# A change to a kernel

A Trainium2 kernel in Tile. Each change is traced through the code before it is run; then its result is given, and at the end why.

## The inputs

From the reference program:

~~~python
D_MODEL = 1024
BATCH = 1
SEQ = 1024
DEPTH = 1
MEM_LEN = 256
EPS = 1e-6
GM_WIDTH = D_MODEL
GM_CHUNK = 128
GM_GROUP_CH = 128
GM_GROUPS = GM_WIDTH // GM_GROUP_CH
S5_WIDTH = D_MODEL // 2
S5_GROUP_CH = 16
S5_GROUPS = S5_WIDTH // S5_GROUP_CH
S5_STATE = 64
CA_HEADS = 4
CA_HEAD_DIM = D_MODEL // CA_HEADS
FFN_HIDDEN = ((8 * D_MODEL + 3 * 256 - 1) // (3 * 256)) * 256
IN_COLS = 2 * GM_WIDTH + S5_WIDTH + 2 * D_MODEL
SPLIT_POINTS = (2 * GM_WIDTH, 2 * GM_WIDTH + S5_WIDTH, 2 * GM_WIDTH + S5_WIDTH + D_MODEL)
kernel_name = 'hybrid_gmlp_s5_memxattn_block'
~~~

The reference program's inputs, by name, type and shape:

~~~text
x: float32 [1, 1024, 1024]
mem: float32 [1, 256, 1024]
g_mix_pre: float32 [1, 1024]
w_in: float32 [1, 1024, 4608]
gm_ln_g: float32 [1, 1024]
gm_ln_b: float32 [1, 1024]
gm_w_s: float32 [1, 8, 128, 128]
gm_b_s: float32 [1, 8, 128]
s5_lam_re: float32 [1, 32, 64]
s5_lam_im: float32 [1, 32, 64]
s5_log_step: float32 [1, 32]
s5_b_re: float32 [1, 32, 64, 16]
s5_b_im: float32 [1, 32, 64, 16]
s5_c_re: float32 [1, 32, 16, 64]
s5_c_im: float32 [1, 32, 16, 64]
s5_d: float32 [1, 32, 16]
s5_w_glu: float32 [1, 512, 512]
w_br_gm: float32 [1, 1024, 1024]
w_br_s5: float32 [1, 512, 1024]
w_mix_out: float32 [1, 1024, 1024]
g_mix_post: float32 [1, 1024]
g_ca_pre: float32 [1, 1024]
g_mem: float32 [1, 1024]
ca_w_q: float32 [1, 1024, 1024]
ca_w_kv: float32 [1, 1024, 2048]
ca_w_o: float32 [1, 1024, 1024]
g_ca_post: float32 [1, 1024]
g_ffn_pre: float32 [1, 1024]
ffn_w_gu: float32 [1, 1024, 5632]
ffn_w_down: float32 [1, 2816, 1024]
g_ffn_post: float32 [1, 1024]
~~~

## The kernel

This version passes the check below. Parts that the changes do not touch are left out, as marked.

~~~python
import math
from contextlib import ExitStack
import concourse.bass as bass
import concourse.tile as tile
from concourse import mybir
from concourse._compat import with_exitstack
from concourse.masks import make_identity
F = mybir.dt.float32
R = mybir.dt.float32r
BF = mybir.dt.bfloat16
I32 = mybir.dt.int32
AF = mybir.ActivationFunctionType
ALU = mybir.AluOpType
AX = mybir.AxisListType
P = 128
D = 1024
SEQ = 1024
MEM = 256
EPS = 1e-6
NG = 32
NST = 64
CH = 16
HID = 2816
NACT = 38
NWS = 8
NRAW = 3
LOOK = 3
NTAIL = 6
SIDES = ("A11", "S1", "S2", "S4", "A12", "S3", "A22")
MAGIC = 12582912.0
class Builder:
    def __init__(self, ctx, tc, ins):
        self.tc, self.nc, self.ins = tc, tc.nc, ins
        self.cp = ctx.enter_context(tc.tile_pool(name="cp", bufs=1))
        self.act = ctx.enter_context(tc.tile_pool(name="act", bufs=NACT))
        self.wr = ctx.enter_context(tc.tile_pool(name="wr", bufs=NRAW))
        self.ws = ctx.enter_context(tc.tile_pool(name="ws", bufs=NWS))
        self.pp = ctx.enter_context(tc.tile_pool(name="pp", bufs=8, space=bass.MemoryType.PSUM))
        self.dr = ctx.enter_context(tc.tile_pool(name="dr", bufs=1, space=bass.MemoryType.DRAM))
        self.jk = ctx.enter_context(tc.tile_pool(name="jk", bufs=2))
        self.stp = ctx.enter_context(tc.tile_pool(name="stp", bufs=8))
# ... lines 42 to 47 left out
    def slot(self, dt=F):
        return self.act.tile([P, 1024], dt, name="act", tag="act")
    def bank(self):
        return self.pp.tile([P, 512], F, name="ps", tag="ps")
    def bg(self, gen, delay=1):
        self.queue.append([self.now + delay, gen])
    def sub(self):
        self.now += 1
        for q in list(self.queue):
            if q[0] <= self.now:
                n = next(q[1], None)
                if n is None:
                    self.queue.remove(q)
                else:
                    q[0] = self.now + n
        self.pump()
    def drain(self):
        while self.queue:
            self.sub()
    def pump(self, n=1):
        while n and self.nsp < len(self.plan) and self.live < NWS - 1 and self.nsp < self.cur + LOOK:
            self.split()
            n -= 1
    def load(self):
        while self.nd < len(self.plan) and self.nd < self.nsp + NRAW:
            src, shape = self.plan[self.nd][1:]
            t = self.wr.tile([P, 1024], F, name="wr", tag="wr")
            v = t if len(shape) == 1 else t.rearrange("p (k c) -> p k c", k=shape[0])
            self.nc.sync.dma_start(v, src)
            self.raws[self.nd] = t
            self.nd += 1
    def split(self):
        self.load()
        t = self.raws.pop(self.nsp)
        hi = self.ws.tile([P, 1024], R, name="ws", tag="ws")
        lo = self.ws.tile([P, 1024], R, name="ws", tag="ws")
        self.nc.scalar.copy(hi, t)
        self.nc.vector.tensor_tensor(out=lo, in0=t, in1=hi.bitcast(F), op=ALU.subtract)
        shape = self.plan[self.nsp][2]
        if len(shape) == 2:
# ... lines 88 to 92 left out
    def get(self, key):
        assert self.plan[self.cur][0] == key, (self.plan[self.cur][0], key)
        while self.nsp <= self.cur:
            assert self.live < NWS - 1
            self.split()
        self.cur += 1
        return self.pairs.pop(self.cur - 1)
    def rel(self):
        self.live -= 2
    def rsqrt_ops(self, y, v, t):
        yield lambda: self.ts(y.bitcast(I32), v.bitcast(I32), -0.5, ALU.mult, 1597463007.0, ALU.add)
        for _ in range(3):
            yield lambda: self.stt(t, y, -0.5, y, ALU.mult, ALU.mult)
            yield lambda: self.tt(t, t, v, ALU.mult)
            yield lambda: self.stt(y, t, 1.5, y, ALU.add, ALU.mult)
    def tt(self, out, a, b, op):
        self.nc.vector.tensor_tensor(out=out, in0=a, in1=b, op=op)
    def stt(self, out, a, s, b, op0, op1):
        self.nc.vector.scalar_tensor_tensor(out=out, in0=a, scalar=s, in1=b, op0=op0, op1=op1)
    def ts(self, out, a, s1, op0, s2=None, op1=None):
        if s2 is None:
            self.nc.vector.tensor_scalar(out=out, in0=a, scalar1=s1, scalar2=None, op0=op0)
        else:
            self.nc.vector.tensor_scalar(out=out, in0=a, scalar1=s1, scalar2=s2, op0=op0, op1=op1)
    def round(self, out, x, f):
        self.ts(out, x, f, ALU.mult, MAGIC, ALU.add)
        self.ts(out, out, -MAGIC, ALU.add)
    def vexp(self, o, x, k, r, i):
# ... lines 121 to 128 left out
        self.round(r, k, 0.5)
        self.tt(k, k, r, ALU.subtract)
        for e in (r, k):
            self.ts(i, e, 127.0, ALU.add, 8388608.0, ALU.mult)
            self.tt(o, o, i.bitcast(F), ALU.mult)
    def vsincos(self, s, c, x, k, r, z, t):
# ... lines 135 to 156 left out
        self.tt(c, c, t, ALU.mult)
        self.tt(c, c, r, ALU.subtract)
        self.tt(s, s, t, ALU.mult)
        self.tt(s, s, k, ALU.add)
# ... lines 161 to 174 left out
    def s5_params_a(self):
# ... lines 176 to 186 left out
        self.dT = self.cp.tile([CH, NG], F, name="dT", tag="dT")
# ... lines 188 to 208 left out
        for lo, n in ((1, 1), (2, 2), (4, 4)):
# ... lines 210 to 213 left out
            self.tt(tmp[:, 0:n], sI, bI, ALU.mult)
            self.tt(oR, oR, tmp[:, 0:n], ALU.subtract)
            self.tt(oI, sR, bI, ALU.mult)
            self.tt(tmp[:, 0:n], sI, bR, ALU.mult)
# ... lines 218 to 231 left out
        self.tt(v, nr, li, ALU.mult)
        self.tt(u, u, v, ALU.subtract)
        self.tt(coI, u, den, ALU.mult)
        self.al, self.be = c(17), c(18)
# ... lines 236 to 244 left out
    def norm1(self, cs, sn, a, b):
        self.tt(a, cs, cs, ALU.mult)
        self.tt(b, sn, sn, ALU.mult)
        self.tt(a, a, b, ALU.add)
        self.ts(a, a, -0.5, ALU.mult, 1.5, ALU.add)
        self.tt(cs, cs, a, ALU.mult)
        self.tt(sn, sn, a, ALU.mult)
    def s5_params_b(self):
# ... lines 253 to 269 left out
        for q in range(10):
            yield 1 if q < 4 else 2
            if q:
                self.tt(a, cs, cs, ALU.mult)
                self.tt(b, sn, sn, ALU.mult)
                self.stt(sn, cs, 2.0, sn, ALU.mult, ALU.mult)
                self.tt(cs, a, b, ALU.subtract)
                self.norm1(cs, sn, a, b)
            if q < 3:
# ... lines 279 to 285 left out
            self.tt(tmp[:, 0:n], sI, bI, ALU.mult)
            self.tt(oR, oR, tmp[:, 0:n], ALU.subtract)
            self.tt(oI, sR, bI, ALU.mult)
            self.tt(tmp[:, 0:n], sI, bR, ALU.mult)
# ... lines 290 to 316 left out
    def s5_params_d(self):
# ... lines 318 to 335 left out
        self.tt(wv, bI, al, ALU.mult)
        self.tt(x2, x2, wv, ALU.subtract)
        self.s5bc = None
        self.tz = self.slot()
# ... lines 340 to 343 left out
    def s5_a(self, b):
        g = slice(4 * b, 4 * b + 4)
        S = self.s5s[b] = {}
# ... lines 347 to 366 left out
        self.tt(wv, y1, fQ, ALU.mult)
        self.tt(c2, c2, wv, ALU.subtract)
        yield 1
    def s5_b(self, b):
# ... lines 371 to 405 left out
    def s5_c(self, b):
# ... lines 407 to 415 left out
        self.tt(wv, lI, hI, ALU.mult)
        self.tt(cv, cv, wv, ALU.subtract)
        yield 2
        self.tt(sv, lR, hI, ALU.mult)
# ... lines 420 to 443 left out
    def s5_d(self, b):
        nc, S = self.nc, self.s5s.pop(b)
        uu, cc = S["u"], S["cc"]
        py = self.bank()
# ... lines 448 to 460 left out
    def mm(self, ps, a, b, start, stop, more=False):
        self.nc.tensor.matmul(ps, a, b, start=start, stop=stop, skip_group_check=more)
    def mm3(self, ps, a, b, first, last, more=False):
        self.mm(ps, a[0], b[0], first, False, more)
        self.mm(ps, a[0], b[1], False, False, more)
        self.mm(ps, a[1], b[0], False, last, more)
    def put(self, dst, src):
        self.nc.scalar.copy(dst[0], src)
        self.nc.vector.tensor_tensor(out=dst[1], in0=src, in1=dst[0].bitcast(F), op=ALU.subtract)
    def put_scaled(self, dst, src, col):
        self.nc.scalar.mul(dst[0], src, col)
        self.stt(dst[1], src, col, dst[0].bitcast(F), ALU.mult, ALU.subtract)
    def pair(self):
        return self.slot(R), self.slot(R)
    def tblock(self, ps, w, c, xs, n=8, every=2):
        for k in range(n):
            self.mm3(ps, (w[0][:, k, c:c + 128], w[1][:, k, c:c + 128]), xs(k), k == 0, k == n - 1)
            if k % every == every - 1:
                self.sub()
    def nblock(self, pss, w, k0, xs, last):
        for t, ps in enumerate(pss):
            for kk in range(2):
                self.mm3(ps, xs(k0 + kk, t), (w[0][:, kk], w[1][:, kk]), k0 + kk == 0, last and kk == 1)
            self.sub()
    def rms_ops(self, st, n):
        v, y, t = st[:, 8:8 + n], st[:, 16:16 + n], st[:, 24:24 + n]
        yield lambda: self.ts(v, st[:, 0:n], 1.0 / D, ALU.mult, EPS, ALU.add)
        yield from self.rsqrt_ops(y, v, t)
    def rms(self, st, n):
        for f in self.rms_ops(st, n):
            f()
        return st[:, 16:16 + n]
    def rms_slow(self, st, n, k=4):
        for j, f in enumerate(self.rms_ops(st, n)):
            f()
            if j % k == k - 1:
                yield 1
    def newst(self):
        return self.stp.tile([P, 64], F, name="st", tag="st")
    def square(self, src, col, n=1024):
        j = self.jk.tile([P, 1024], BF, name="jk", tag="jk", bufs=1)
        self.nc.scalar.activation(out=j[:, 0:n], in_=src, func=AF.Square, accum_out=col)
    def bcast(self, src):
        t = self.slot()
        self.nc.sync.dma_start(t, src.partition_broadcast(P))
        return t
    def turn(self, xs, gi, dst, ks=range(8)):
        for k in ks:
            ps = self.bank()
            for t, x in enumerate(xs):
                self.nc.tensor.transpose(ps[:, t * 128:t * 128 + 128], x[:, k * 128:k * 128 + 128], self.ident)
            self.put_scaled(dst(k), ps[:, 0:128 * len(xs)], self.gc[:, gi * 8 + k:gi * 8 + k + 1])
            yield 1
    def halves(self):
        return [[None] * 4, [None] * 4]
    def hv(self, tt, half, k, new=False):
        if tt[half][k // 2] is None:
            assert new
            tt[half][k // 2] = self.pair()
        o = (k % 2) * 512
        return tuple(x[:, o:o + 512] for x in tt[half][k // 2])
    def consts(self):
        nc, i = self.nc, self.ins
        self.ident = self.cp.tile([P, P], F, name="ident", tag="ident")
        make_identity(nc, self.ident)
        g = self.cp.tile([32, P], F, name="grow", tag="grow")
        for j, n in enumerate(("g_mix_pre", "g_ca_pre", "g_ffn_pre", "g_mem")):
            nc.sync.dma_start(g[8 * j:8 * j + 8], i[n][0].rearrange("(k p) -> k p", p=P))
        self.gc = self.cp.tile([P, 32], F, name="gc", tag="gc")
        ps = self.bank()
        nc.tensor.transpose(ps[:, 0:32], g, self.ident[0:32, 0:32])
        nc.vector.tensor_copy(self.gc, ps[:, 0:32])
    def make_plan(self):
        i, pl = self.ins, self.plan
        T = lambda key, w, c, n=128: pl.append((key, w[:, c:c + n].rearrange("(k p) c -> p k c", p=P), (w.shape[0] // P, n)))
        N = lambda key, w, c, kp: pl.append((key, w[256 * kp:256 * kp + 256, c:c + 512].rearrange("(k p) c -> p k c", p=P), (2, 512)))
# ... lines 537 to 569 left out
    def start(self):
        nc, i = self.nc, self.ins
        mem, x = i["mem"][0], i["x"][0]
        self.kvd = self.dr.tile([4, P, 1024], F, name="kvd", tag="kvd")
# ... lines 574 to 596 left out
        def xgen():
# ... lines 598 to 612 left out
            self.s5_load()
            self.bg(self.s5_gen(), 5)
        self.bg(xgen())
        for c in range(2):
            ks = self.slot()
# ... lines 618 to 637 left out
    def s5_gen(self):
# ... lines 639 to 664 left out
        for q in range(4):
            y = self.yq.pop(q)
            self.yT.append(self.pair())
            for jh in range(2):
# ... lines 669 to 694 left out
    def gates(self):
        nc = self.nc
        self.gd = {n: self.dr.tile([8, P, 1024], F, name=n + "d", tag=n + "d") for n in ("ga", "gb", "mb")}
# ... lines 698 to 709 left out
    def u_block(self, m):
        w = self.get(("u", m))
        u = self.us[m] = self.slot()
        for half in range(2):
            ps = self.bank()
            self.tblock(ps, w, 0, self.hs(half))
            self.nc.scalar.activation(out=u[:, half * 512:half * 512 + 512], in_=ps, func=AF.Gelu_apprx_tanh)
            if half:
                self.rel()
    def s5_out(self):
# ... lines 720 to 745 left out
        def lg(m):
            gb[m] = self.slot()
            nc.sync.dma_start(gb[m], self.gd["gb"][m])
        lg(0)
        late = None
        for m in range(8):
            if m < 7:
                lg(m + 1)
            if m % 2 == 0:
                w = self.get(("bs", m // 2))
            g = gb.pop(m)
            for half in range(2):
                o = slice(half * 512, half * 512 + 512)
# ... lines 759 to 767 left out
    def tmp(self):
        return self.jk.tile([P, 512], F, name="tm", tag="tm")
    def v_phase(self):
# ... lines 771 to 775 left out
        def ln(half):
# ... lines 777 to 780 left out
            for t in range(4):
                j = self.jk.tile([P, 1024], BF, name="jk", tag="jk", bufs=1)
# ... lines 783 to 796 left out
        for cb in range(2):
            ws = []
            for half in range(2):
# ... lines 800 to 810 left out
                if cb:
                    self.bg(ln(half))
        w = self.slot()
        nc.sync.dma_start(w.rearrange("p (g s) -> p g s", g=8), i["gm_w_s"][0].rearrange("g t s -> t g s"))
# ... lines 815 to 817 left out
        def wturn():
            for h in range(2):
                ps = self.bank()
                for g in range(4):
                    o = (4 * h + g) * 128
                    nc.tensor.transpose(ps[:, g * 128:g * 128 + 128], w[:, o:o + 128], self.ident)
                nc.scalar.copy(self.wt[:, h * 512:h * 512 + 512], ps)
                yield 1
        self.bg(wturn(), 9)
    def gm_phase(self):
        nc, i = self.nc, self.ins
        bs = self.bcast(i["gm_b_s"][0].rearrange("g t -> (g t)"))
        self.ygm = [None] * 8
        def gates(gs):
            for g in gs:
                yield from gate(g)
        def gate(g):
            y = self.pair()
            u, v = self.us.pop(g), self.vg[g]
            self.vg[g] = None
            for half in range(2):
# ... lines 839 to 851 left out
        for m in range(2, 8):
            self.u_block(m)
            if m >= 4:
                self.bg(gates({4: (0, 1), 5: (2, 3), 6: (4, 5), 7: (6,)}[m]))
        self.hT = None
        self.drain()
        for _ in gate(7):
            pass
    def merge(self):
        nc = self.nc
        ld = {}
        def lg(m):
            ld[m] = (self.slot(), self.slot())
            nc.sync.dma_start(ld[m][0], self.gd["ga"][m])
            nc.sync.dma_start(ld[m][1], self.gd["mb"][m])
        lg(0)
        self.mg = self.halves()
        for m in range(8):
            if m < 7:
                lg(m + 1)
            w = self.get(("a", m))
            g, b = ld.pop(m)
            for half in range(2):
                o = slice(half * 512, half * 512 + 512)
# ... lines 876 to 883 left out
    def proj(self, key, src, resid, gpost, spill, gi, sink=None):
# ... lines 885 to 913 left out
        for half in range(2):
            st = self.newst()
            if None in src[half]:
                self.drain()
            os_ = [self.slot() for _ in range(4)]
            xr = [self.slot() for _ in range(4)]
            for t in range(4):
                nc.sync.dma_start(xr[t], resid[4 * half + t])
            for cb in range(2):
                if sink and half and cb:
                    self.bg(self.f_preps())
                pss = [self.bank() for _ in range(4)]
                for kp in range(4):
                    w = self.get((key, half, cb, kp))
                    self.nblock(pss, w, 2 * kp, lambda k, t: tuple(s[:, t * 128:t * 128 + 128] for s in self.hv(src, half, k)), kp == 3)
                    self.rel()
                for t, ps in enumerate(pss):
                    self.square(ps, st[:, 40 + 4 * cb + t:41 + 4 * cb + t], 512)
                    nc.vector.tensor_copy(os_[t][:, cb * 512:cb * 512 + 512], ps)
            src[half] = None
            self.bg(chain(half, st, os_, xr))
        return dst
    def attention(self, hc):
        nc = self.nc
        kvs = [self.pair() for _ in range(4)]
        def lkv():
            for n in range(4):
                t = self.slot()
                nc.sync.dma_start(t, self.kvd[n])
                yield 6
                self.put(kvs[n], t)
        self.bg(lkv(), 12)
        kT = lambda h, dc: tuple(s[:, ((2 * h + dc) % 4) * 256:((2 * h + dc) % 4) * 256 + 256] for s in kvs[h // 2])
        vv = lambda mc, c: tuple(s[:, c * 128:c * 128 + 128] for s in kvs[2 + mc])
        q, o = self.halves(), self.halves()
        def qblock(half, m):
            w = self.get(("q", half, m))
            ps = self.bank()
            self.tblock(ps, w, 0, lambda k: self.hv(hc, half, k))
            self.put(self.hv(q, half, m, True), ps)
            self.rel()
        def head(half, h):
            e = self.slot()
            st = self.newst()
            ev = e.rearrange("p (t m) -> p t m", t=4)
            for b in range(2):
                ps = self.bank()
                for t in range(2):
                    for dc in range(2):
                        qq = self.hv(q, half, 2 * h + dc)
                        c = (2 * b + t) * 128
                        self.mm3(ps[:, t * 256:t * 256 + 256], tuple(s[:, c:c + 128] for s in qq), kT(h, dc), dc == 0, dc == 1)
                mx = st[:, 2 * b:2 * b + 2]
                nc.vector.tensor_reduce(out=mx, in_=ps.rearrange("p (t m) -> p t m", t=2), axis=AX.X, op=ALU.max)
                self.ts(mx, mx, -1.0 / 16, ALU.mult)
                for t in range(2):
                    k = 2 * b + t
                    nc.scalar.activation(out=ev[:, k], in_=ps[:, t * 256:t * 256 + 256], func=AF.Exp, scale=1.0 / 16,
                                         bias=st[:, k:k + 1], accum_out=st[:, 8 + k:9 + k])
                yield 1
            q[half][h] = None
            nc.vector.reciprocal(st[:, 16:20], st[:, 8:12])
            self.tt(ev, ev, st[:, 16:20].unsqueeze(2).to_broadcast([P, 4, 256]), ALU.mult)
            yield 3
            p = self.pair()
            for mc in range(2):
                ps = self.bank()
                for t in range(4):
                    c = t * 256 + mc * 128
                    nc.tensor.transpose(ps[:, t * 128:t * 128 + 128], e[:, c:c + 128], self.ident)
                self.put(tuple(s[:, mc * 512:mc * 512 + 512] for s in p), ps)
                yield 1
            yield 1
            for db in range(2):
                ps = self.bank()
                for mc in range(2):
                    self.mm3(ps, vv(mc, 2 * h + db), tuple(s[:, mc * 512:mc * 512 + 512] for s in p), mc == 0, mc == 1)
                self.put(self.hv(o, half, 2 * h + db, True), ps)
                yield 1
        def heads(half):
            def two(h):
                yield from head(half, h)
                yield from head(half, h + 2)
            self.bg(two(0))
            self.bg(two(1), 6)
        for m in range(8):
            qblock(0, m)
        heads(0)
        for m in range(8):
            qblock(1, m)
        self.drain()
        hc[0] = hc[1] = None
        heads(1)
        return o
    def fx(self, name, k, new=False):
        tt = self.fxs.setdefault(name, [None, None])
        if tt[k // 2] is None:
            assert new
            tt[k // 2] = self.pair()
        o = (k % 2) * 512
        return tuple(x[:, o:o + 512] for x in tt[k // 2])
    def f_sink(self, half, os_):
        nc = self.nc
        f = self.ff
        f[half] = [self.slot() for _ in range(4)]
        v = lambda h, k: f[h][k // 2][:, (k % 2) * 512:(k % 2) * 512 + 512]
        names = (("11", "21"), ("12", "22"))[half]
        for k in range(8):
            ps = self.bank()
            for t, x in enumerate(os_):
                nc.tensor.transpose(ps[:, t * 128:t * 128 + 128], x[:, k * 128:k * 128 + 128], self.ident)
            nc.scalar.mul(v(half, k), ps, self.gc[:, 16 + k:17 + k])
            if names[k // 4] != "12":
                self.put(self.fx(names[k // 4], k % 4, True), v(half, k))
            yield 1
        os_.clear()
        if half == 0:
            return
        yield 2
        for k in range(4):
            b11, b21, b12, b22 = v(0, k), v(0, k + 4), v(1, k), v(1, k + 4)
            self.tt(b11, b12, b11, ALU.subtract)
            self.tt(b12, b22, b12, ALU.subtract)
            self.tt(b22, b22, b11, ALU.subtract)
            self.tt(b21, b21, b22, ALU.subtract)
            yield 2
            for n, b in (("T1", b11), ("T3", b12), ("T2", b22), ("T4", b21)):
                self.put(self.fx(n, k, True), b)
                yield 1
            if k % 2:
                for h in range(2):
                    f[h][k // 2] = f[h][k // 2 + 2] = None
    def f_raw(self, kind, m):
        gu = self.ins["ffn_w_gu"][0]
        ld = lambda t, c: self.nc.sync.dma_start(t.rearrange("p (k c) -> p k c", k=8),
                                                 gu[:, c:c + 128].rearrange("(k p) c -> p k c", p=P))
        g, u = self.wr.tile([P, 1024], F, name="wr", tag="wr"), None
        ld(g, m * 128)
        if kind != "first":
            u = self.slot()
            ld(u, HID + m * 128)
        return g, u
    def f_prep(self, kind, raw):
        g, u = raw
        g0, g1 = g[:, 0:512], g[:, 512:1024]
        def op(src):
            while self.live >= NWS:
                yield 1
            t = self.ws.tile([P, 1024], R, name="ws", tag="ws")
            self.live += 1
            self.put((t[:, 0:512], t[:, 512:1024]), src)
            self.ops.append(t)
            yield 1
        if kind == "first":
            yield from op(g0)
            yield from op(g1)
            return
        u0, u1 = u[:, 0:512], u[:, 512:1024]
        s, d = self.tmp(), self.tmp()
        self.tt(d, u0, u1, ALU.add)
        if kind == "all":
            yield from op(g0)
            yield from op(d)
            self.tt(s, d, g0, ALU.subtract)
            yield from op(s)
            yield from op(g1)
        else:
            self.tt(s, d, g0, ALU.subtract)
            yield from op(s)
            yield from op(d)
        self.tt(d, g0, u0, ALU.subtract)
        yield from op(d)
        self.tt(s, g1, s, ALU.subtract)
        yield from op(s)
        yield from op(u1)
    def f_preps(self):
        while self.nd < len(self.plan):
            yield 1
        raw = self.f_raw(*self.todo[0])
        while self.nsp < len(self.plan):
            yield 1
        for j, (kind, m) in enumerate(self.todo):
            while kind != "first" and self.ff[1][3] is not None:
                yield 1
            nxt = self.f_raw(*self.todo[j + 1]) if j + 1 < len(self.todo) else None
            yield 1
            yield from self.f_prep(kind, raw)
            raw = nxt
    def ffn(self, out):
        nc = self.nc
        nm = HID // P
        np_ = nm // 2
        actd = self.dr.tile([7 * np_, P, 512], F, name="actd", tag="actd")
        at = lambda side, j: actd[SIDES.index(side) * np_ + j]
        late = []
        def store(*new):
            while late:
                nc.scalar.dma_start(*late.pop(0))
            late.extend(new)
        def sides(e, o, z, j):
            h0, h1 = slice(0, 512), slice(512, 1024)
            self.tt(z[:, h0], e[:, h1], o[:, h1], ALU.add)
            self.tt(z[:, h1], z[:, h0], e[:, h0], ALU.subtract)
            self.tt(e[:, h1], e[:, h0], e[:, h1], ALU.subtract)
            self.tt(e[:, h0], o[:, h0], z[:, h1], ALU.subtract)
            return (at("S1", j), z[:, h0]), (at("S2", j), z[:, h1]), (at("S3", j), e[:, h1]), (at("S4", j), e[:, h0])
        def prod(ps, name, first, drop):
            while not self.ops:
                self.sub()
            w = self.ops.pop(0)
            for k in range(4):
                self.mm3(ps, (w[:, k * 128:k * 128 + 128], w[:, 512 + k * 128:640 + k * 128]), self.fx(name, k),
                         first and k == 0, k == 3, not first)
                if k == 2:
                    self.sub()
            self.live -= 1
            if drop:
                del self.fxs[name]
            self.sub()
        even = []
        def first(m):
            b, c = self.bank(), self.bank()
            t = self.slot()
            prod(b, "11", True, False)
            nc.scalar.copy(t[:, 0:512], b)
            prod(c, "21", True, False)
            self.tt(t[:, 512:1024], c, t[:, 0:512], ALU.add)
            nc.scalar.activation(out=t[:, 512:1024], in_=t[:, 512:1024], func=AF.Silu)
            store((self.pd[m], t))
        def block(kind, m):
            end = m == nm - 1
            b, d = self.bank(), self.bank()
            if kind == "all":
                e = self.bank()
                o, z = self.slot(), self.slot()
                o0, o1, z0, sa = o[:, 0:512], o[:, 512:1024], z[:, 0:512], o[:, 0:512]
                prod(b, "11", True, end)
                nc.scalar.copy(o0, b)
                prod(d, "T1", True, end)
                nc.scalar.copy(o1, d)
                prod(b, "T2", False, end)
                nc.scalar.copy(z0, b)
                prod(e, "21", True, end)
                self.tt(o0, e, o0, ALU.add)
                nc.scalar.activation(out=o0, in_=o0, func=AF.Silu)
            else:
                if end:
                    del self.fxs["11"], self.fxs["21"]
                o, z = self.oz[m]
                o0, o1, z0, sa = o[:, 0:512], o[:, 512:1024], z[:, 0:512], z[:, 512:1024]
                prod(b, "T2", True, end)
                self.tt(z0, b, o0, ALU.add)
                prod(d, "T1", True, end)
                self.tt(o1, d, o0, ALU.add)
            prod(b, "T3", False, end)
            self.tt(o1, b, o1, ALU.add)
            prod(d, "22", False, end)
            self.tt(z0, d, z0, ALU.add)
            nc.scalar.activation(out=z0, in_=z0, func=AF.Silu)
            prod(b, "T4", False, end)
            if kind != "all":
                self.tt(o0, b, o0, ALU.add)
                self.tt(o0, o0, sa, ALU.mult)
            else:
                self.tt(o0, b, sa, ALU.mult)
            self.tt(o1, o1, z0, ALU.mult)
            j = m // 2
            if m % 2 == 0:
                even.append(o)
                store((at("A11", j), o0))
            else:
                store()
                store((at("A12", j), o0), (at("A22", j), o1), *sides(even.pop(), o, z, j))
        ops = []
        for j, (kind, m) in enumerate(self.todo):
            if kind == "first":
                first(m)
                continue
            while self.ff[1][3] is not None:
                self.sub()
            if m == nm - 1:
                self.bg(self.d_prep(actd, ops), 8)
            for k, n in self.todo[j:j + 2]:
                if k == "rest" and n not in self.oz:
                    o, z = self.oz[n] = self.slot(), self.slot()
                    nc.sync.dma_start(o[:, 0:512], self.pd[n][:, 0:512])
                    nc.sync.dma_start(z[:, 512:1024], self.pd[n][:, 512:1024])
            block(kind, m)
        self.fxs = None
        store()
        self.down(ops, out)
    def d_prep(self, actd, ops):
        nc = self.nc
        np_ = HID // P // 2
        dn = self.ins["ffn_w_down"][0]
        wd, al = {}, []
        n = len(SIDES) * np_
        h = slice(0, 512), slice(512, 1024)
        A, S = ALU.add, ALU.subtract
        def lw(s):
            p, k = divmod(s, np_)
            q = {0: (0, 0), 1: (0, 1), 2: (1, 1), 4: (1, 0)}.get(p)
            if q is None:
                return
            m = 2 * k + q[0]
            if m not in wd:
                wd[m] = self.slot()
            nc.sync.dma_start(wd[m][:, h[q[1]]], dn[m * P:m * P + P, h[q[1]]])
        def la(s):
            t = self.wr.tile([P, 1024], F, name="wr", tag="wr")
            al.append(t)
            c = min(2, n - s)
            nc.sync.dma_start(t[:, 0:c * 512].rearrange("p (m c) -> p m c", m=c), actd[s:s + c].rearrange("m p c -> p m c"))
        ahead = 6
        def sums():
            for first, f in ((np_ - 2, lambda: self.tt(a[:, h[0]], a[:, h[1]], a[:, h[0]], S)),
                             (2 * np_ - 2, lambda: self.tt(a[:, h[0]], b[:, h[1]], a[:, h[0]], S)),
                             (3 * np_, lambda: self.tt(a[:, h[1]], b[:, h[1]], a[:, h[1]], S)),
                             (4 * np_ + 1, lambda: self.tt(b[:, h[0]], b[:, h[0]], a[:, h[0]], S))):
                for k in range(np_):
                    a, b = wd[2 * k], wd.get(2 * k + 1)
                    yield first + k, f
            a = b = None
            yield n, None
        todo = sums()
        nxt = None
        for s in range(ahead):
            if s < 4 and s % 2 == 0:
                la(s)
            lw(s)
        for s in range(n):
            p, k = divmod(s, np_)
            end = s >= n - NTAIL
            while (len(ops) >= NTAIL) if end else (self.live > NWS - 2 or len(ops) >= 3):
                yield 1
            m, o = ((0, 0), (0, 0), (0, 0), (1, 1), (1, 0), (0, 1), (1, 0))[p]
            src = wd[2 * k + m][:, h[o]]
            if end:
                t, w = self.slot(R), self.slot(R)
            else:
                t, w = (self.ws.tile([P, 1024], R, name="ws", tag="ws") for _ in range(2))
                self.live += 2
            x = al[0][:, h[s % 2]]
            nc.scalar.copy(w[:, h[0]], src)
            nc.scalar.copy(t[:, h[0]], x)
            if s >= np_ - 2:
                nxt = nxt or next(todo)
                while nxt[0] <= s:
                    nxt[1]()
                    nxt = next(todo)
            self.tt(w[:, h[1]], src, w[:, h[0]].bitcast(F), S)
            self.tt(t[:, h[1]], x, t[:, h[0]].bitcast(F), S)
            ops.append((t, w))
            if s % 2:
                al.pop(0)
            if s + ahead < n:
                lw(s + ahead)
            if s % 2 == 0 and s + 4 < n:
                la(s + 4)
            t = w = x = src = None
            if p == 6:
                wd[2 * k] = wd[2 * k + 1] = None
            yield 1
    def down(self, ops, out):
        nc = self.nc
        np_ = HID // P // 2
        h = slice(0, 512), slice(512, 1024)
        A = ALU.add
        X, Y = ([self.bank() for _ in range(4)] for _ in range(2))
        xr = [None] * 8
        def take():
            while not ops:
                self.sub()
            return ops.pop(0)
        def mm(ps, op, t, first, last, more):
            a, w = op
            self.mm3(ps, (a[:, t * 128:t * 128 + 128], a[:, 512 + t * 128:640 + t * 128]), (w[:, h[0]], w[:, h[1]]), first, last, more)
        def run(ps, first, n=np_, then=None):
            for k in range(n):
                op = take()
                for t in range(4):
                    mm(ps[t], op, t, first and k == 0, k == np_ - 1, not first)
                    if then and k == np_ - 1:
                        then(t)
                    if t % 2:
                        self.sub()
                self.live -= 2
                op = None
        def quarters():
            s = self.slot(), self.slot()
            return [s[t // 2][:, h[t % 2]] for t in range(4)]
        def each(*fs, wait=1):
            for t in range(4):
                for f in fs:
                    f(t)
                    yield wait
        def lx(ts_):
            for t in ts_:
                xr[t] = self.slot()
                nc.sync.dma_start(xr[t], self.x2d[t])
        def finish(os_, st):
            yield from each(lambda t: self.tt(os_[t][:, h[0]], Y[t], p1[t], A))
            for t in range(4):
                self.square(os_[t], st[:, t:t + 1])
                yield 1
            yield from self.rms_slow(st, 4)
            r = st[:, 16:20]
            for t in range(4):
                self.stt(os_[t], os_[t], r[:, t:t + 1], gB, ALU.mult, ALU.mult)
                yield 1
                self.tt(os_[t], os_[t], xr[t], A)
                nc.gpsimd.dma_start(out[t * P:t * P + P], os_[t])
                xr[t] = os_[t] = None
                yield 2
            lx(range(4, 8))
        run(X, True)
        p1 = quarters()
        self.bg(each(lambda t: nc.scalar.copy(p1[t], X[t])))
        run(Y, True)
        p5 = quarters()
        self.bg(each(lambda t: nc.scalar.copy(p5[t], Y[t])))
        run(X, False)
        u2 = quarters()
        self.bg(each(lambda t: nc.scalar.copy(u2[t], X[t])))
        os_ = [self.slot() for _ in range(4)]
        run(Y, False, then=lambda t: nc.scalar.copy(os_[t][:, h[1]], Y[t]))
        self.bg(each(lambda t: self.tt(os_[t][:, h[1]], os_[t][:, h[1]], u2[t], A)))
        gB = self.bcast(self.ins["g_ffn_post"][0])
        lx(range(4))
        run(Y, True)
        u2 = None
        self.bg(finish(os_, self.newst()))
        os_ = None
        u3 = quarters()
        run(X, False, then=lambda t: nc.scalar.copy(u3[t], X[t]))
        st = self.newst()
        def mid():
            yield from each(lambda t: self.tt(p5[t], u3[t], p5[t], A),
                            lambda t: self.square(p5[t], st[:, 40 + t:41 + t], 512))
            self.ts(st[:, 40:44], st[:, 40:44], EPS * D, A)
            yield from each(lambda t: self.tt(p5[t], p5[t], gB[:, h[1]], ALU.mult))
        self.bg(mid())
        p1 = None
        run(X, False, np_ - NTAIL)
        o = quarters()
        tail = [take() for _ in range(NTAIL)]
        pend = None
        for t in range(4):
            for j, op in enumerate(tail):
                mm(X[t], op, t, False, j == NTAIL - 1, True)
                if j % 2:
                    self.sub()
                if j == 1 and pend:
                    pend()
            q, b = st[:, 44 + t:45 + t], st[:, 40 + t:41 + t]
            self.square(X[t], q, 512)
            self.tt(o[t], X[t], gB[:, h[0]], ALU.mult)
            v, z, r, w = (st[:, 4 * t + j:4 * t + j + 1] for j in range(4))
            self.ts(v, q, b, A, 1.0 / D, ALU.mult)
            self.ts(z, q, b, A, -0.5 / D, ALU.mult)
            self.ts(r.bitcast(I32), v.bitcast(I32), -0.5, ALU.mult, 1597463007.0, A)
            for _ in range(3):
                self.stt(w, r, z, r, ALU.mult, ALU.mult)
                self.stt(r, w, 1.5, r, A, ALU.mult)
            def pend(t=t, r=r):
                x = xr[4 + t]
                y = out[(4 + t) * P:(4 + t) * P + P]
                for q, c in ((o[t], h[0]), (p5[t], h[1])):
                    self.stt(q, q, r, x[:, c], ALU.mult, A)
                    nc.sync.dma_start(y[:, c], q)
        self.drain()
        pend()
    def go(self, out):
# ... lines 1387 to 1389 left out
        self.x1d = self.dr.tile([8, P, 1024], F, name="x1d", tag="x1d")
        self.x2d = self.dr.tile([8, P, 1024], F, name="x2d", tag="x2d")
# ... lines 1392 to 1407 left out
        self.pd = self.dr.tile([nm, P, 1024], F, name="pd", tag="pd")
# ... lines 1409 to 1411 left out
def block_kernel(ctx, tc, *aps):
    ins = dict(zip(_INS, aps))
    with tc.manual_schedule():
        Builder(ctx, tc, ins).go(aps[len(_INS)][0])
_INS = ['x', 'mem', 'g_mix_pre', 'w_in', 'gm_ln_g', 'gm_ln_b', 'gm_w_s', 'gm_b_s',
# ... lines 1417 to 1420 left out
_OUTS = [((1, 1024, 1024), 'float32')]
def kernel(**inputs):
# ... lines 1423 to 1429 left out
    for name in _INS:
        a = _np.ascontiguousarray(inputs[name])
        arrays[f"in_{name}_dram"] = a
        args.append(nc.dram_tensor(f"in_{name}_dram", a.shape, _mybir.dt.from_np(a.dtype), kind="ExternalInput").ap())
    for i, (shape, dtype) in enumerate(_OUTS):
        dt = _mybir.dt.from_np(_np.dtype(dtype))
        args.append(nc.dram_tensor(f"out_{i}_dram", shape, dt, kind="ExternalOutput").ap())
# ... lines 1437 to 1439 left out
    got = tuple(r.results[0][f"out_{i}_dram"] for i in range(len(_OUTS)))
    return got[0]
~~~

## The check

Each version is built for the chip and then run in the instruction-level simulator with its race detector on. The run must end, and the outputs must be finite and agree with the reference within bounds. A version can fail by a data race, a semaphore race, a deadlock, NaN or inf, wrong values, a read of memory that it has not written, or a refusal by the build. The simulator fills memory that was never written with NaN and refuses most reads of bytes that still belong to an earlier tile. Tile gives a tile its slot at its first write; tiles of one tag take their slots in the order in which the code first writes them, while other ready work may be reordered; a deadlock over slots is found when the kernel is built.

## Change 1, to the kernel above

~~~diff
--- before.py
+++ after.py
@@ -1112,11 +1112,11 @@
             late.extend(new)
         def sides(e, o, z, j):
             h0, h1 = slice(0, 512), slice(512, 1024)
-            self.tt(z[:, h0], e[:, h1], o[:, h1], ALU.add)
-            self.tt(z[:, h1], z[:, h0], e[:, h0], ALU.subtract)
-            self.tt(e[:, h1], e[:, h0], e[:, h1], ALU.subtract)
-            self.tt(e[:, h0], o[:, h0], z[:, h1], ALU.subtract)
-            return (at("S1", j), z[:, h0]), (at("S2", j), z[:, h1]), (at("S3", j), e[:, h1]), (at("S4", j), e[:, h0])
+            for side, out, a, b, f in (("S1", z[:, h0], e[:, h1], o[:, h1], ALU.add), ("S2", z[:, h1], z[:, h0], e[:, h0], ALU.subtract),
+                                       ("S3", e[:, h1], e[:, h0], e[:, h1], ALU.subtract), ("S4", e[:, h0], o[:, h0], z[:, h1], ALU.subtract)):
+                yield 1
+                self.tt(out, a, b, f)
+                store((at(side, j), out))
         def prod(ps, name, first, drop):
             while not self.ops:
                 self.sub()
@@ -1183,7 +1183,8 @@
                 store((at("A11", j), o0))
             else:
                 store()
-                store((at("A12", j), o0), (at("A22", j), o1), *sides(even.pop(), o, z, j))
+                store((at("A12", j), o0), (at("A22", j), o1))
+                self.bg(sides(even.pop(), o, z, j), 2)
         ops = []
         for j, (kind, m) in enumerate(self.todo):
             if kind == "first":
~~~

### Trace

**Step 1. The diff, hunk by hunk.**
- Hunk 1: `sides` becomes a generator. The same four `self.tt` calls on `e`, `o`, `z` ("act" slots) run one per `yield 1`, each followed by `store((at(side, j), out))`. It touches the list `late`, the ScalarE DMA queue and the DRAM tile `actd`, rows of S1 to S4.
- Hunk 2: an odd block stores only A12 and A22 at once and queues `sides(even.pop(), o, z, j)` with delay 2. It touches `self.queue`, the lifetime of three "act" slots, and the trace order relative to `d_prep`, the final `store()` and `down`.

**Step 2. Are the arithmetic and the names unchanged?**
The tuple gives S1 = e1 + o1 into z0, S2 = z0 − e0 into z1, S3 = e0 − e1 into e1, S4 = o0 − z1 into e0. These match the removed lines in operands and order. All are fp32 SBUF `[128, 512]` operands on VectorE starting at partition 0, which is legal. The loop name `out` is local to `sides`, so `ffn`'s `out` passed to `self.down` is intact. `even.pop()` is evaluated at the call, so the right tile is bound.

**Step 3. Does `sub` drive the generator correctly?**
`sub` does `n = next(q[1], None)` and removes the entry on `None`. Let block m end at `now` = T.
- T+2: reaches the first `yield 1`.
- T+3: S1 computed, then `store`.
- T+4: S2. T+5: S3.
- T+6: S4, the loop ends, the entry is removed.

**Step 4. When is each DMA traced?**
`store` first runs `while late: nc.scalar.dma_start(*late.pop(0))`, then `late.extend(new)`. Each item is therefore issued by the next `store` call, not by its own.
- T+3 issues A12 and A22 and queues S1.
- T+4 issues S1, T+5 issues S2, T+6 issues S3.
- S4 stays in `late` until someone calls `store` again.

Is a queued source overwritten before its DMA is traced? S1's source z0 is only read by S2. S2's source z1 is only read by S4. S3's source e1 is not written again. S3 reads e0 before S4 overwrites it. A11 (from e0) was issued by the `store()` at the end of the odd block, before S4 writes e0, so Tile sees that write after the read.

**Step 5. First and middle trips.**
nm = 2816/128 = 22 and np_ = 11, so odd m runs 1 to 21 and j runs 0 to 10. The order of `self.todo` is set in lines of `go` that are left out. Each `prod` calls `sub` at `k == 2` and at its end. A "rest" block has 5 prods (at least 10 subs), an "all" block has 7 (at least 14), and `first` has 2 (at least 4) and itself ends in `store`. After m = 1 or m = 11 the generator finishes at T+6, inside the following work, and the `store` that ends a later block issues S4. For j = 0 to 9, all seven sides reach `actd`.

**Step 6. The last trip.**
`if m == nm - 1: self.bg(self.d_prep(actd, ops), 8)` and `end = m == nm - 1`, which deletes the `fxs` entries, make m = 21 the last block. It is odd, with j = 10. The printed sequence is:
- `store()`, then `store((at("A12", j), o0), (at("A22", j), o1))`, then `self.bg(sides(...), 2)`.
- The loop ends. `self.fxs = None`, then `store()` issues A12 and A22 of j = 10. No `sub` has run since T, so the generator has not started.
- `self.down(ops, out)` calls `sub` in `take` and in `run`.

With `late` empty at the start: T+3 queues S1, T+4 issues S1, T+5 issues S2, T+6 issues S3 and queues S4. Is there any later `store`? `down`, `d_prep`, `finish` and `mid` contain none. `late` is local to `ffn`, which returns after `down`. The DMA to `at("S4", 10)` is never traced.

**Step 7. Which bytes, and who reads them?**
`SIDES = ("A11", "S1", "S2", "S4", "A12", "S3", "A22")` puts S4 at index 3, so the row is 3·11 + 10 = 43 of 77. `d_prep` loads pairs: `if s % 2 == 0 and s + 4 < n: la(s + 4)`. At s = 38, `la(42)` has c = min(2, 77 − 42) = 2 and reads `actd[42:44]`, which is 128 × 512 × 4 = 262,144 bytes of row 42 and the same of row 43. Only `at` addresses `actd` for writing, each (side, j) pair once, so nothing else writes row 43. At s = 43 (p = 3, k = 10), `x = al[0][:, h[1]]` is split into `t`. That operand is consumed in the fourth run, `run(Y, False, then=...)`, and flows into `os_[t][:, h[1]]`, through `finish`, into `out` rows 0 to 511.

**Step 8. Are S1 to S3 of j = 10 traced before their loads?**
S1 is row 21, loaded by `la(20)` at s = 16. `d_prep` stops at `len(ops) >= 3` until `down` takes operands, so at T it has reached at most s = 3. Each step ends in `yield 1`, so by T+4 it is at most at s = 7, well short of 16. S2 (row 32, `la(32)` at s = 28) and S3 (row 65, `la(64)` at s = 60) come later still. A11 of j = 10 (row 10, `la(10)` at s = 6) was issued at the end of block 21, before s = 6 can be reached. These reads have their writers first in trace order, and Tile orders them.

**Step 9. Slots and neighbours.**
`e`, `o` and `z` now live six subs longer, while the next block takes two slots and, for "rest", the prefetch takes two more. The total against `NACT = 38` cannot be formed, since `self.todo` is left out. A slot deadlock at build is possible but not shown. The delayed VectorE ops sit between PSUM evacuations, touch no PSUM bank and need only tiles already complete. The DMA triggers on the ScalarE queue wait on VectorE ops traced earlier, which depend on nothing later.

**Step 10. Weighing.**
One fault holds on every schedule: row 43 of `actd` has no writer and is read by `la(42)`. A slot deadlock would be met earlier, at build, but it is only possible. The missing row belongs to a DRAM pool tile. If the simulator refuses that load as a read of unwritten bytes, the run stops there. If it hands over its NaN fill, NaN enters `t`, the Y banks and the output. The first wrong event is the load itself, so the forecast is a failure by a read of memory never written, with NaN in the output as the close alternative.

Verdict before the run: it reads memory that it has not written, or goes out of bounds (chance of passing: 3 in 100).

### Result

The version produced NaN or inf.

~~~text
NonfiniteError: actd_8131 has 65536 nan elements, 50%
~~~

## Trying a fix

Step 6 found the fault: no later `store` issues S4 of j = 10. The message's 65536 NaN are one 128 × 512 row, half of the two-row load `la(42)` in step 7. A flush inside `sides`, after S4 is queued, covers every pair, including the last.

~~~diff
--- before.py
+++ after.py
@@ -1118,4 +1118,5 @@
                 self.tt(out, a, b, f)
                 store((at(side, j), out))
+            store()
         def prod(ps, name, first, drop):
             while not self.ops:
~~~

The closing `store()` traces the S4 DMA right after its subtract, long before `la(42)` at s = 38, so row 43 has a writer. It adds no slot and no further `yield`, and it drops `late`'s hold on `e` sooner than the version that already built. For its data the DMA waits only on a VectorE op traced before it, so no cycle arises. A second fault hidden by the NaN stays possible, but none shows in the printed lines. Chance of passing: 93 in 100.

The patched version passed the check.

The pass confirms that the missing flush was the fault, and the patch cures it: every S4 row now has a writer (the patched version was not run on a chip). The background `sides` stays. What is given up is the one-call lag for S4, whose ScalarE DMA is now traced in the same sub as its subtract, after that of S3. A `yield 1` before the new `store()` would keep that lag.

## Why change 1 failed

By the code, `store` issues only what earlier calls queued, so the last item needs a later call. In the passing kernel all four sides entered `late` inside `block`, before the `store()` after `self.fxs = None`, which flushed them.

A chip would be harmed too (not run): by the code, stale bytes would feed `run(Y, False, then=...)` and `out` rows 0 to 511.

The trace in hindsight. One claim is false: step 9 says that `e`, `o` and `z` now live six subs longer. In the passing kernel their DMAs already waited in `late` until the `store` at the end of the next block. After the change `o` and `z` are last used at T+6, so where a "rest" or "all" block follows (at least 10 subs) they finish earlier and `e` no later. The claim fits the last block, whose flush came at once. Step 6 decided the case, and step 7 gave the row and its load.

Step 10 left open whether the load is refused or receives the NaN fill, and ranked refusal first. The result settles this: the NaN was reported in `actd`, before any output.

Steps 5 and 9 leaned on the left-out order of `self.todo`. The slot deadlock that step 9 called possible did not occur: the failing version built and ran, and the patched version passed with `sides` still in the background.

To carry over. When calls to a helper that issues each DMA one call late are moved into a background generator, run the last trip by hand and find the call that flushes the final queued item before its reader is traced.
